# A change to a kernel

A Trainium2 kernel in Tile. Each change is traced through the code before it is run; then its result is given, and at the end why.

## The inputs

From the reference program:

~~~python
D_MODEL = 1024
BATCH = 1
SEQ = 256
DEPTH = 2
HEAD_DIM = 64
HEADS_A = 8
HEADS_B = 8
HEADS_C = 8
WIDTH = HEADS_A * HEAD_DIM
N_BRANCH = 3
ROPE_DIM = HEAD_DIM // 4
ROPE_THETA = 500000.0
MOBA_BLOCK = 256
MOBA_TOPK = 3
MOBA_Q_CHUNK = 32
IDX_HEADS = 8
IDX_DIM = 64
DSA_TOPK_MAX = 256
Q_BLOCK = 128
RMS_EPS = 1e-6
SECTION_SIZES = (
    WIDTH, WIDTH, WIDTH, WIDTH,
    WIDTH, WIDTH, WIDTH, WIDTH,
    WIDTH, WIDTH, WIDTH, WIDTH,
    IDX_HEADS * IDX_DIM, IDX_DIM, IDX_HEADS,
    HEADS_C,
    N_BRANCH * D_MODEL,
)
D_IN = sum(SECTION_SIZES)
SPLIT_POINTS = tuple(int(v) for v in np.cumsum(SECTION_SIZES)[:-1])
GRID_W = 64
CTX_LEN = 256
N_FOURIER_GROUPS = 4
FOURIER_GROUP_DIM = D_MODEL // 8
FOURIER_WIDTH = N_FOURIER_GROUPS * FOURIER_GROUP_DIM
N_SGU_HEADS = 4
SGU_HEAD_DIM = D_MODEL // 8
SGU_WIDTH = N_SGU_HEADS * SGU_HEAD_DIM
CHUNK = 128
EVEN_IN_WIDTH = FOURIER_WIDTH + 2 * SGU_WIDTH
EVEN_OUT_WIDTH = FOURIER_WIDTH + SGU_WIDTH
NA_HEADS = 16
def setup_inputs(seed=0):
    out = dict(first_inputs(seed))
    for name, value in second_inputs(seed + 1).items():
        if name != "x":
            out[name + "_2"] = value
    return out
def setup_inputs(seed=0):
    import zlib
    import numpy as np
    out = dict(_drawn_inputs(seed))
    spreads = {}
    factors = {'norm_gain': 3.842,
     'even_b_s_2': 3.418,
     'odd_q_g_2': 8.0,
     'odd_k_g_2': 8.0,
     'odd_rpb_2': 38.052,
     'ffn_conv_b_2': 8.0}
    for name, (base, spread) in spreads.items():
        noise = np.random.default_rng([zlib.crc32(name.encode()), seed]).standard_normal(out[name].shape)
        drawn = base * np.exp(spread * noise) if base else spread * noise
        out[name] = __import__('jax').numpy.asarray(drawn.astype(out[name].dtype))
    for name, factor in factors.items():
        out[name] = (out[name] * factor).astype(out[name].dtype)
    return out
~~~

## The kernel

This version passes the check below.

~~~python
from contextlib import ExitStack
import numpy as np
import concourse.bass as bass
import concourse.tile as tile
from concourse import mybir
from concourse._compat import with_exitstack
F32 = mybir.dt.float32
F32R = mybir.dt.float32r
I32 = mybir.dt.int32
AF = mybir.ActivationFunctionType
ALU = mybir.AluOpType
AX = mybir.AxisListType
PSUM = bass.MemoryType.PSUM
P = 128
D = 1024
S = 256
KD = D // P
NEG = -1e30
BIG = 3.0e38
FF = 2816
NF = FF // P
NH = NF // 2
EPS = 1e-6
_C = {}
_CN = 0
def _col(name, n):
    global _CN
    _C[name] = (_CN, n)
    _CN += n
for _n, _w in (
    ("ident", 128), ("cos", 32), ("sin", 32), ("m0", 128), ("m1", 256), ("tri", 128), ("ones", 128),
    ("win", 64), ("chan", 256), ("tokc", 512), ("toks", 512),
):
    _col(_n, _w)
_C1 = _C["chan"][0]
def shape_constants():
    c = {n: np.zeros((P, w), np.float64) for n, (_, w) in _C.items()}
    p = np.arange(P)
    c["ident"][:] = np.eye(P)
    inv = np.power(np.float32(500000.0), -np.arange(0, 16, 2, dtype=np.float32) / np.float32(16))
    ang = (np.arange(S, dtype=np.float32)[:, None] * inv[None, :]).astype(np.float32).astype(np.float64)
    for t in range(2):
        a = ang[t * P:(t + 1) * P]
        c["cos"][:, t * 16:t * 16 + 16] = np.concatenate([np.cos(a), np.cos(a)], 1)
        c["sin"][:, t * 16:t * 16 + 16] = np.concatenate([-np.sin(a), np.sin(a)], 1)
    c["m0"][:] = np.where(p[None, :] <= p[:, None], 0.0, NEG)
    c["m1"][:] = np.where(np.arange(S)[None, :] <= p[:, None] + P, 0.0, NEG)
    c["tri"][:] = (p[:, None] <= p[None, :]).astype(np.float64)
    c["ones"][:] = 1.0
    qc = p % 64
    start = np.clip(qc - 8, 0, 48)[:, None]
    kc = np.arange(64)[None, :]
    c["win"][:] = np.where((kc >= start) & (kc < start + 16), 0.0, NEG)
    w = 2 * np.pi * np.outer(p, p) / P
    c["chan"][:, :P] = np.cos(w)
    c["chan"][:, P:] = np.sin(w)
    tt = np.arange(S)
    w = 2 * np.pi * np.outer(tt, tt) / S
    o = 1.0 / np.sqrt(S * P)
    for t in range(2):
        c["tokc"][:, t * S:(t + 1) * S] = np.cos(w[t * P:(t + 1) * P]) * o
        c["toks"][:, t * S:(t + 1) * S] = -np.sin(w[t * P:(t + 1) * P]) * o
    return np.concatenate([c[n] for n in _C], 1).astype(np.float32)
_V = {}
_VN = 0
for _n, _w in (
    ("ng0", 8), ("ng1", 8), ("n1g0", 8), ("n1g1", 8), ("n2g0", 8), ("n2g1", 8),
    ("c", 16), ("qg", 1), ("kg", 1),
    ("cw00", 22), ("cw01", 22), ("cw02", 22), ("cb0", 22),
    ("cw10", 22), ("cw11", 22), ("cw12", 22), ("cb1", 22),
):
    _V[_n] = (_VN, _w)
    _VN += _w
@with_exitstack
def tile_model(ctx: ExitStack, tc: tile.TileContext, A: dict, out: bass.AP, dbg=None):
    nc = tc.nc
    PE, ACT, DVE, POOL, SP = nc.tensor, nc.scalar, nc.vector, nc.gpsimd, nc.sync
    cp = ctx.enter_context(tc.tile_pool(name="cp", bufs=1))
    wp = ctx.enter_context(tc.tile_pool(name="wp", bufs=1))
    sp = ctx.enter_context(tc.tile_pool(name="sp", bufs=1))
    dp = ctx.enter_context(tc.tile_pool(name="dp", bufs=1, space=bass.MemoryType.DRAM))
    pm = ctx.enter_context(tc.tile_pool(name="pm", bufs=1, space=PSUM))
    px = ctx.enter_context(tc.tile_pool(name="px", bufs=1, space=PSUM))
    turn = [None]
    def ps_mm(name):
        if turn[0] is not None:
            turn[0] += 1
            if turn[0] % 4 == 0:
                return px.tile([P, 512], F32, tag="x", bufs=1, name=name)
        return pm.tile([P, 512], F32, tag="mm", bufs=3, name=name)
    def ps_at(name):
        return pm.tile([P, 512], F32, tag="at", bufs=2, name=name)
    def ps_tr(name):
        return pm.tile([P, 512], F32, tag="tr", bufs=2, name=name)
    cst = cp.tile([P, _C1], F32, name="cst")
    vec = cp.tile([P, _VN], F32, name="vec")
    x_sb = cp.tile([P, 2, D], F32, name="x_sb")
    SP.dma_start(x_sb, A["x"].rearrange("(t p) d -> p t d", p=P))
    SP.dma_start(vec, A["vec"])
    SP.dma_start(cst, A["cst"][:, :_C1])
    def C(name, a=0, b=None):
        o, w = _C[name]
        return cst[:, o + a:o + (w if b is None else b)]
    def C2(t, name, a=0, b=None):
        o, w = _C[name]
        return t[:, o - _C1 + a:o - _C1 + (w if b is None else b)]
    def V(name, a=0, b=None):
        o, w = _V[name]
        return vec[:, o + a:o + (w if b is None else b)]
    ident = C("ident")
    uid = [0]
    def nm(s):
        uid[0] += 1
        return f"{s}{uid[0]}"
    def piece(src):
        _, nk, cn = src.shape
        raw = wp.tile([P, nk, cn], F32, tag="raw", bufs=3, name=nm("raw"))
        SP.dma_start(raw, src)
        hi = wp.tile([P, nk, cn], F32R, tag="whi", bufs=5, name=nm("whi"))
        lo = wp.tile([P, nk, cn], F32R, tag="wlo", bufs=5, name=nm("wlo"))
        ACT.activation(hi, raw, AF.Copy)
        DVE.tensor_sub(lo, raw, hi.bitcast(F32))
        return hi, lo, nk
    filler = [None]
    def fill(n=1):
        for _ in range(n):
            if filler[0] is not None and next(filler[0], 0) == 0:
                filler[0] = None
    def chunk(src, step=2):
        kt = src.shape[1]
        return [piece(src[:, k:min(k + step, kt), :]) for k in range(0, kt, step)]
    def mm_tok(ps, pieces, xh, xl, tsl):
        kt = sum(n for _, _, n in pieces)
        k = 0
        for hi, lo, nk in pieces:
            for i in range(nk):
                PE.matmul(ps, xh[:, k, tsl], hi[:, i, :], start=k == 0, stop=False)
                PE.matmul(ps, xh[:, k, tsl], lo[:, i, :], start=False, stop=False)
                PE.matmul(ps, xl[:, k, tsl], hi[:, i, :], start=False, stop=k == kt - 1)
                k += 1
    def mm_feat(ps, pieces, m, xh, xl):
        kt = sum(n for _, _, n in pieces)
        k = 0
        msl = slice(m * P, (m + 1) * P)
        for hi, lo, nk in pieces:
            for i in range(nk):
                PE.matmul(ps, hi[:, i, msl], xh[:, k, :], start=k == 0, stop=False)
                PE.matmul(ps, hi[:, i, msl], xl[:, k, :], start=False, stop=False)
                PE.matmul(ps, lo[:, i, msl], xh[:, k, :], start=False, stop=k == kt - 1)
                k += 1
    def rsqrt(v, n):
        i = sp.tile([P, n], I32, tag="rni", bufs=2, name=nm("rsi"))
        y = sp.tile([P, n], F32, tag="rny", bufs=4, name=nm("rsy"))
        t = sp.tile([P, n], F32, tag="rnt", bufs=2, name=nm("rst"))
        DVE.tensor_scalar(i, v.bitcast(I32), 1, None, op0=ALU.arith_shift_right)
        DVE.tensor_scalar(y.bitcast(I32), i, -1.0, float(0x5F3759DF), op0=ALU.mult, op1=ALU.add)
        for _ in range(3):
            DVE.tensor_mul(t, y, y)
            DVE.scalar_tensor_tensor(t, t, -0.5, v, op0=ALU.mult, op1=ALU.mult)
            DVE.scalar_tensor_tensor(y, t, 1.5, y, op0=ALU.add, op1=ALU.mult)
        return y
    class Row:
        def __init__(self, ap):
            self.ap = ap
            self.ss = None
        def square(self, n):
            if n == 0:
                self.ss = sp.tile([P, 2], F32, tag="rss", bufs=8, name=nm("rss"))
                self.u = sp.tile([P, 1], F32, tag="rsu", bufs=8, name=nm("rsu"))
            junk = sp.tile([P, 512], F32, tag="t512", bufs=4, name=nm("junk"))
            ACT.activation(junk, self.ap[:, n * 512:n * 512 + 512], AF.Square, accum_out=self.ss[:, n:n + 1])
            if n == 0:
                DVE.tensor_scalar(self.u, self.ss[:, 0:1], 1.0 / D, EPS, op0=ALU.mult, op1=ALU.add)
        def rstd(self):
            v = sp.tile([P, 1], F32, tag="rsv", bufs=4, name=nm("rsv"))
            w = sp.tile([P, 1], F32, tag="rsw", bufs=4, name=nm("rsw"))
            i = sp.tile([P, 1], I32, tag="rsi", bufs=4, name=nm("rsi"))
            y = sp.tile([P, 1], F32, tag="rsy", bufs=4, name=nm("rsy"))
            t = sp.tile([P, 1], F32, tag="rst", bufs=4, name=nm("rst"))
            DVE.scalar_tensor_tensor(v, self.ss[:, 1:2], 1.0 / D, self.u, op0=ALU.mult, op1=ALU.add)
            DVE.tensor_scalar(i, v.bitcast(I32), 1, None, op0=ALU.arith_shift_right)
            DVE.tensor_scalar(y.bitcast(I32), i, -1.0, float(0x5F3759DF), op0=ALU.mult, op1=ALU.add)
            DVE.tensor_scalar_mul(w, v, -0.5)
            for _ in range(3):
                DVE.scalar_tensor_tensor(t, y, w, y, op0=ALU.mult, op1=ALU.mult)
                DVE.scalar_tensor_tensor(y, t, 1.5, y, op0=ALU.add, op1=ALU.mult)
            return y
        def norm_T(self, gains, shifts, hh, hl, o):
            y = self.rstd()
            xs = sp.tile([P, D], F32, tag="big", bufs=2, name=nm("xs"))
            DVE.tensor_scalar_mul(xs, self.ap, y)
            for g in range(2):
                ps = ps_tr(nm("pT"))
                f = sp.tile([P, 4, P], F32, tag="t512", bufs=4, name=nm("hf"))
                for i in range(4):
                    k = 4 * g + i
                    PE.transpose(ps[:, i * P:(i + 1) * P], xs[:, k * P:(k + 1) * P], ident)
                for i in range(4):
                    k = 4 * g + i
                    if shifts is None:
                        ACT.activation(f[:, i, :], ps[:, i * P:(i + 1) * P], AF.Copy, scale=gains[:, k:k + 1])
                    else:
                        ACT.activation(f[:, i, :], ps[:, i * P:(i + 1) * P], AF.Identity, scale=gains[:, k:k + 1],
                                       bias=shifts[:, k:k + 1])
                hd = hh[:, 4 * g:4 * g + 4, o:o + P]
                DVE.tensor_copy(hd, f)
                DVE.tensor_sub(hl[:, 4 * g:4 * g + 4, o:o + P], f, hd.bitcast(F32))
    def split_to(hi, lo, src):
        ACT.activation(hi, src, AF.Copy)
        DVE.tensor_sub(lo, src, hi.bitcast(F32))
    modd = dp.tile([2, 2, 6 * D], F32, name="modd")
    def ada(layer, pool, cs):
        for g in range(6):
            s0 = g * 1024
            bias = pool.tile([P, 256], F32, tag="adab", bufs=1, name=nm("adab"))
            for j in range(4):
                SP.dma_start(bias[32 * j:32 * j + 2, :],
                             A["ada_b"][layer:layer + 1, s0 + j * 256:s0 + j * 256 + 256].broadcast_to([2, 256]))
            ps = px.tile([P, 512], F32, tag="x", bufs=1, name=nm("pada"))
            for k in range(KD):
                raw = pool.tile([P, 1024], F32, tag="adaw", bufs=2, name=nm("adaw"))
                SP.dma_start(raw, A["ada_w"][layer, g, :, k, :])
                for j in range(4):
                    PE.matmul(ps[32 * j:32 * j + 2, 0:256], cs[:, 2 * k:2 * k + 2], raw[:, j * 256:j * 256 + 256],
                              start=k == 0, stop=k == KD - 1, tile_position=(0, 32 * j))
                if k == KD - 1:
                    row = pool.tile([P, 256], F32, tag="adar", bufs=1, name=nm("adar"))
                    for j in range(4):
                        r = slice(32 * j, 32 * j + 2)
                        DVE.scalar_tensor_tensor(row[r, :], ps[r, 0:256], 0.5, bias[r, :], op0=ALU.mult, op1=ALU.add)
                        SP.dma_start(modd[layer, :, s0 + j * 256:s0 + j * 256 + 256], row[r, :])
                yield 1
    def block1(pa):
        fb = pa.tile([P, 2, 8], F32, name="fb")
        for l in range(2):
            SP.dma_start(fb[:, l, :], A["fbias"][l:l + 1, :].broadcast_to([P, 8]))
        one = pa.tile([P, 1], F32, name="one")
        DVE.memset(one, 1.0)
        cs = pa.tile([P, 16], F32, name="cs")
        ACT.activation(cs, V("c"), AF.Tanh, scale=0.5)
        DVE.scalar_tensor_tensor(cs, cs, 1.0, V("c"), op0=ALU.add, op1=ALU.mult)
        def rope(q3, t):
            h = q3.shape[1]
            tmp = pa.tile([P, 8, 16], F32, tag="rope", bufs=2, name=nm("rope"))[:, :h, :]
            cos = C("cos", t * 16, t * 16 + 16).unsqueeze(1).broadcast_to([P, h, 16])
            sin = C("sin", t * 16, t * 16 + 16).unsqueeze(1).broadcast_to([P, h, 16])
            DVE.tensor_mul(tmp[:, :, 0:8], q3[:, :, 8:16], sin[:, :, 0:8])
            DVE.tensor_mul(tmp[:, :, 8:16], q3[:, :, 0:8], sin[:, :, 8:16])
            DVE.tensor_mul(q3[:, :, 0:16], q3[:, :, 0:16], cos)
            DVE.tensor_add(q3[:, :, 0:16], q3[:, :, 0:16], tmp)
        def layer(l, hT, done):
            W = A["w_in"][l]
            hh, hl = hT
            def tok(t):
                return slice(t * P, (t + 1) * P)
            def heads_T(pieces, kind, scale, dst):
                for t in range(2):
                    ps = ps_mm(nm("pq"))
                    mm_tok(ps, pieces, hh, hl, tok(t))
                    ps2 = None
                    if kind in ("q", "k"):
                        qs = pa.tile([P, 8, 66], F32, tag="qs", bufs=2, name=nm("qs"))
                        ACT.activation(qs[:, :, 0:64], ps.rearrange("p (h d) -> p h d", h=8), AF.Copy, scale=scale)
                        ci = cum[:, t, :].unsqueeze(2)
                        if kind == "q":
                            POOL.memset(qs[:, :, 64:65], 1.0)
                            DVE.tensor_copy(qs[:, :, 65:66], ci)
                        else:
                            DVE.tensor_scalar_mul(qs[:, :, 64:65], ci, -1.0)
                            POOL.memset(qs[:, :, 65:66], 1.0)
                        for g in range(2):
                            ps2 = ps_tr(nm("pqT"))
                            for h in range(4):
                                PE.transpose(ps2[:66, h * P:(h + 1) * P], qs[:, g * 4 + h, :], ident)
                            DVE.tensor_copy(dst[:, g * 4:g * 4 + 4, tok(t)],
                                            ps2[:66, :].rearrange("p (h t) -> p h t", h=4))
                    else:
                        qs = pa.tile([P, 512], F32, tag="qs", bufs=2, name=nm("qs"))
                        ACT.activation(qs, ps, AF.Copy, scale=scale)
                        rope(qs.rearrange("p (h d) -> p h d", h=8), t)
                        ps2 = ps_tr(nm("pqT"))
                        for h in range(4):
                            PE.transpose(ps2[:, h * P:(h + 1) * P], qs[:, h * P:(h + 1) * P], ident)
                        DVE.tensor_copy(dst[:, :, tok(t)], ps2.rearrange("p (h t) -> p h t", h=4))
                fill()
            def values(pieces):
                v = pa.tile([P, 2, 512], F32, tag="v", bufs=2, name=nm("v"))
                for t in range(2):
                    ps = ps_mm(nm("pv"))
                    mm_tok(ps, pieces, hh, hl, tok(t))
                    ACT.activation(v[:, t, :], ps, AF.Copy)
                fill()
                return v
            def gates(pieces):
                g = pa.tile([P, 4, S], F32, tag="g", bufs=2, name=nm("g"))
                for m in range(0, 4, 2):
                    ps = ps_mm(nm("pg"))
                    mm_feat(ps[:, :S], pieces, m, hh, hl)
                    mm_feat(ps[:, S:], pieces, m + 1, hh, hl)
                    th = sp.tile([P, 512], F32, tag="t512", bufs=4, name=nm("th"))
                    ACT.activation(th, ps, AF.Tanh, scale=0.5)
                    DVE.scalar_tensor_tensor(g[:, m:m + 2, :].rearrange("p a t -> p (a t)"), th, 1.0, ps,
                                             op0=ALU.add, op1=ALU.mult)
                fill()
                return g
            def attend(qT, kT, v, g, mask0, mask1, oh, ol):
                wide = len(qT.shape) == 3 and qT.shape[1] == 8
                for hp in range(4):
                    mx = pa.tile([P, 4], F32, tag="mx", bufs=3, name=nm("mx"))
                    sm_ = pa.tile([P, 4], F32, tag="sum", bufs=3, name=nm("sum"))
                    pr = []
                    for j in range(2):
                        h = 2 * hp + j
                        if wide:
                            q_, k_ = qT[:, h, :], kT[:, h, :]
                        else:
                            q_, k_ = qT[64 * j:64 * j + 64, hp, :], kT[64 * j:64 * j + 64, hp, :]
                        ps = ps_at(nm("psc"))
                        PE.matmul(ps[:, 0:128], q_[:, 0:128], k_[:, 0:128], start=True, stop=True)
                        PE.matmul(ps[:, 128:384], q_[:, 128:256], k_, start=True, stop=True)
                        s_ = pa.tile([P, 384], F32, tag="s", bufs=3, name=nm("s"))
                        DVE.tensor_tensor_reduce(s_[:, 0:128], ps[:, 0:128], mask0, -1.0, BIG, ALU.add, ALU.min,
                                                 mx[:, 2 * j:2 * j + 1])
                        DVE.tensor_tensor_reduce(s_[:, 128:384], ps[:, 128:384], mask1, -1.0, BIG, ALU.add, ALU.min,
                                                 mx[:, 2 * j + 1:2 * j + 2])
                        for q, sl in ((0, slice(0, 128)), (1, slice(128, 384))):
                            ACT.activation(s_[:, sl], s_[:, sl], AF.Exp, scale=-1.0,
                                           bias=mx[:, 2 * j + q:2 * j + q + 1],
                                           accum_out=sm_[:, 2 * j + q:2 * j + q + 1])
                        pr.append(s_)
                    DVE.reciprocal(sm_, sm_)
                    pT = []
                    for j in range(2):
                        for q, sl in ((0, slice(0, 128)), (1, slice(128, 384))):
                            DVE.tensor_scalar_mul(pr[j][:, sl], pr[j][:, sl], sm_[:, 2 * j + q:2 * j + q + 1])
                        ps = ps_tr(nm("ppT"))
                        for b in range(3):
                            PE.transpose(ps[:, b * P:(b + 1) * P], pr[j][:, b * P:(b + 1) * P], ident)
                        t_ = pa.tile([P, 384], F32, tag="pT", bufs=3, name=nm("pT"))
                        ACT.activation(t_, ps[:, :384], AF.Copy)
                        pT.append(t_)
                    po = ps_at(nm("po"))
                    for j in range(2):
                        h = 2 * hp + j
                        PE.matmul(po[64 * j:64 * j + 64, 0:256], v[:, 0, h * 64:h * 64 + 64], pT[j][:, 0:256],
                                  start=True, stop=False)
                    for j in range(2):
                        h = 2 * hp + j
                        PE.matmul(po[64 * j:64 * j + 64, 128:256], v[:, 1, h * 64:h * 64 + 64], pT[j][:, 256:384],
                                  start=False, stop=True)
                    o = pa.tile([P, S], F32, tag="t256", bufs=4, name=nm("o"))
                    DVE.tensor_mul(o, po[:, :S], g[:, hp, :])
                    split_to(oh[:, hp, :], ol[:, hp, :], o)
            qki = pa.tile([P, 8, S], F32, tag="qk", bufs=3, name=nm("qki"))
            qi, ki = qki[:, 0:4, :], qki[:, 4, :]
            heads_T(chunk(W[12]), "rope", 1.0, qi)
            sw = chunk(A["w_sm"][l], 8)
            ps = ps_mm(nm("psm"))
            mm_feat(ps[:, :S], sw, 0, hh, hl)
            smT = pa.tile([P, S], F32, tag="t256", bufs=4, name=nm("smT"))
            ACT.activation(smT, ps[:, :S], AF.Copy)
            sm = pa.tile([P, 2, P], F32, tag="sm", name=nm("sm"))
            ps = ps_tr(nm("psm"))
            for t in range(2):
                PE.transpose(ps[:, tok(t)], smT[:, tok(t)], ident)
            DVE.tensor_copy(sm, ps[:, :S])
            wi = pa.tile([P, 2, 8], F32, tag="wi", name=nm("wi"))
            DVE.tensor_scalar_mul(wi, sm[:, :, 64:72], float(np.float32(8 ** -0.5 * 64 ** -0.5)))
            z = pa.tile([P, 2, 8], F32, tag="z", name=nm("z"))
            lf = pa.tile([P, 2, 8], F32, tag="lf", name=nm("lf"))
            az = pa.tile([P, 2, 8], F32, tag="az", name=nm("az"))
            DVE.tensor_tensor(z, sm[:, :, 72:80], fb[:, l, :].unsqueeze(1).broadcast_to([P, 2, 8]), op=ALU.add)
            DVE.tensor_scalar_min(lf, z, 0.0)
            DVE.scalar_tensor_tensor(az, lf, -2.0, z, op0=ALU.mult, op1=ALU.add)
            ACT.activation(az, az, AF.Exp, scale=-1.0)
            ACT.activation(az, az, AF.Ln, bias=one)
            DVE.tensor_sub(lf, lf, az)
            cum = pa.tile([P, 2, 8], F32, tag="cum", name=nm("cum"))
            ps = ps_tr(nm("pcum"))
            PE.matmul(ps[:, 0:8], C("tri"), lf[:, 0, :], start=True, stop=True)
            PE.matmul(ps[:, 8:16], C("ones"), lf[:, 0, :], start=True, stop=False)
            PE.matmul(ps[:, 8:16], C("tri"), lf[:, 1, :], start=False, stop=True)
            DVE.tensor_copy(cum, ps[:, 0:16])
            ps = ps_tr(nm("pki"))
            for t in range(2):
                rope(sm[:, t:t + 1, 0:16], t)
                dup = pa.tile([P, P], F32, tag="dup", bufs=2, name=nm("dup"))
                DVE.tensor_copy(dup[:, 0:64], sm[:, t, 0:64])
                DVE.tensor_copy(dup[:, 64:128], sm[:, t, 0:64])
                PE.transpose(ps[:, tok(t)], dup, ident)
            DVE.tensor_copy(ki, ps[:, :S])
            sel = []
            for t in range(2):
                n = (t + 1) * P
                cm = C("m0") if t == 0 else C("m1")
                acc = pa.tile([P, n], F32, tag=f"acc{t}", name=nm("acc"))
                DVE.memset(acc, 0.0)
                for h in range(8):
                    hs = slice(64 * (h % 2), 64 * (h % 2) + 64)
                    ps = ps_at(nm("pix"))[:, :n]
                    PE.matmul(ps, qi[hs, h // 2, tok(t)], ki[hs, :n], start=True, stop=True)
                    r = pa.tile([P, S], F32, tag="t256", bufs=4, name=nm("r"))[:, :n]
                    ACT.activation(r, ps, AF.Relu)
                    DVE.scalar_tensor_tensor(acc, r, wi[:, t, h:h + 1], acc, op0=ALU.mult, op1=ALU.add)
                DVE.tensor_add(acc, acc, cm)
                cur = acc
                for r in range(8):
                    m8 = pa.tile([P, 8], F32, tag="m8", bufs=2, name=nm("m8"))
                    DVE.max(m8, cur)
                    nxt = pa.tile([P, S], F32, tag="wk", bufs=2, name=nm("wk"))[:, :n]
                    DVE.match_replace(nxt, m8, cur, -BIG)
                    cur = nxt
                sl = pa.tile([P, n], F32, tag=f"sel{t}", name=nm("sel"))
                DVE.tensor_tensor(sl, cur, acc, op=ALU.is_equal)
                DVE.scalar_tensor_tensor(sl, sl, NEG, cm, op0=ALU.mult, op1=ALU.min)
                sel.append(sl)
            outs = []
            mh = ml = None
            for b in range(3):
                if b < 2:
                    qk = pa.tile([P, 8, S], F32, tag="qk", bufs=3, name=nm("qk"))
                    qT, kT = qk[:, 0:4, :], qk[:, 4:8, :]
                    heads_T(chunk(W[4 * b]), "rope", 0.125, qT)
                    heads_T(chunk(W[4 * b + 1]), "rope", 1.0, kT)
                else:
                    qT = pa.tile([P, 8, S], F32, tag="qk", bufs=3, name=nm("qT"))[:66]
                    kT = pa.tile([P, 8, S], F32, tag="qk", bufs=3, name=nm("kT"))[:66]
                    heads_T(chunk(W[4 * b]), "q", 0.125, qT)
                    heads_T(chunk(W[4 * b + 1]), "k", 1.0, kT)
                v = values(chunk(W[4 * b + 2]))
                g = gates(chunk(W[4 * b + 3]))
                oh = pa.tile([P, 4, S], F32R, tag="oh", bufs=2, name=nm("oh"))
                ol = pa.tile([P, 4, S], F32R, tag="ol", bufs=2, name=nm("ol"))
                m0, m1 = (sel[0], sel[1]) if b == 1 else (C("m0"), C("m1"))
                attend(qT, kT, v, g, m0, m1, oh, ol)
                outs.append((oh, ol))
                if dbg is not None and l == 0:
                    for hp in range(4):
                        o = pa.tile([P, S], F32, tag="t256", bufs=4, name=nm("dbgo"))
                        DVE.tensor_add(o, oh[:, hp, :].bitcast(F32), ol[:, hp, :].bitcast(F32))
                        SP.dma_start(dbg["o"][b, hp], o)
                if b == 0:
                    mac = pa.tile([P, KD, S], F32, tag="mac", name=nm("mac"))
                merge_from = {0: [], 1: [0], 2: [1, 2]}[b]
                for n in merge_from:
                    if n == 2:
                        mh = pa.tile([P, KD, S], F32R, tag="qk", bufs=3, name=nm("mh"))
                        ml = pa.tile([P, KD, S], F32R, tag="qk", bufs=3, name=nm("ml"))
                    for c2 in range(2):
                        pcs = chunk(W[13 + 2 * n + c2])
                        ths = []
                        for m in range(0, 4, 2):
                            ps = ps_mm(nm("pmg"))
                            mm_feat(ps[:, :S], pcs, m, hh, hl)
                            mm_feat(ps[:, S:], pcs, m + 1, hh, hl)
                            th = pa.tile([P, 512], F32, tag="mth", bufs=3, name=nm("mth"))
                            ACT.activation(th, ps, AF.Tanh, scale=0.5)
                            ths.append(th)
                        fill()
                        pcs = chunk(A["w_branch"][l, n, c2])
                        for m in range(0, 4, 2):
                            k = c2 * 4 + m
                            ps = ps_mm(nm("py"))
                            mm_feat(ps[:, :S], pcs, m, outs[n][0], outs[n][1])
                            mm_feat(ps[:, S:], pcs, m + 1, outs[n][0], outs[n][1])
                            th = ths[m // 2]
                            mk = mac[:, k:k + 2, :].rearrange("p a t -> p (a t)")
                            if n == 0:
                                DVE.scalar_tensor_tensor(mk, th, 1.0, ps, op0=ALU.add, op1=ALU.mult)
                            else:
                                DVE.scalar_tensor_tensor(th, th, 1.0, ps, op0=ALU.add, op1=ALU.mult)
                                DVE.tensor_add(mk, mk, th)
                            if n == 2:
                                split_to(mh[:, k:k + 2, :].rearrange("p a t -> p (a t)"),
                                         ml[:, k:k + 2, :].rearrange("p a t -> p (a t)"), mk)
                        fill()
            for c2 in range(2):
                pcs = chunk(A["w_out"][l, c2])
                for t in range(2):
                    ps = ps_mm(nm("pw"))
                    mm_tok(ps, pcs, mh, ml, tok(t))
                    xs = xr[t].ap[:, c2 * 512:c2 * 512 + 512]
                    DVE.scalar_tensor_tensor(xs, ps, 0.25, xs, op0=ALU.mult, op1=ALU.add)
                    xr[t].square(c2)
                    if c2 == 1:
                        done(t)
                fill()
        def h_tiles():
            return (pa.tile([P, KD, S], F32R, tag="hh", name=nm("hh")), pa.tile([P, KD, S], F32R, tag="hl", name=nm("hl")))
        def steps():
            yield from ada(0, pa, cs)
            yield from ada(1, pa, cs)
        filler[0] = steps()
        hT = h_tiles()
        for t in range(2):
            for n in range(2):
                xr[t].square(n)
            xr[t].norm_T(V("ng0"), None, hT[0], hT[1], t * P)
        fill(2)
        nxt = []
        def done0(t):
            if not nxt:
                nxt.append(h_tiles())
            xr[t].norm_T(V("ng1"), None, nxt[0][0], nxt[0][1], t * P)
        def done1(t):
            y = xr[t].rstd()
            for n in range(2):
                xs = xr[t].ap[:, n * 512:n * 512 + 512]
                DVE.scalar_tensor_tensor(xs, xs, y, fg[:, n * 512:n * 512 + 512], op0=ALU.mult, op1=ALU.mult)
                xr[t].square(n)
        layer(0, hT, done0)
        fill(4)
        fg = pa.tile([P, D], F32, name="fg")
        SP.dma_start(fg, A["final_gain"][0:1, :].broadcast_to([P, D]))
        layer(1, nxt[0], done1)
        fill(1000)
    xr = [Row(x_sb[:, t, :]) for t in range(2)]
    with tc.tile_pool(name="pa", bufs=1, reuse_waits="tile") as pa:
        block1(pa)
    turn[0] = 0
    if dbg is not None:
        SP.dma_start(dbg["x1"].rearrange("(t p) d -> p t d", p=P), x_sb)
    b2 = ctx.enter_context(tc.tile_pool(name="b2", bufs=1, reuse_waits="tile"))
    c_sb = b2.tile([P, 2, D], F32, name="c_sb")
    SP.dma_start(c_sb, A["ctx"].rearrange("(t p) d -> p t d", p=P))
    mod = b2.tile([P, 2, 2, 48], F32, name="mod")
    def load_mod(l):
        for s in range(2):
            SP.dma_start(mod[:, l, s, :], modd[l, s].rearrange("(k p) -> p k", p=P), allow_slow_non_contiguous=True)
    def load_gates(pool, l, i, ss):
        o = (2 + 3 * i) * D
        gb = pool.tile([P, len(ss), D], F32, name=nm("gb"))
        for s in ss:
            SP.dma_start(gb[:, s, :], modd[l, s:s + 1, o:o + D].broadcast_to([P, D]))
        return gb
    def gain(l, s, i, g):
        t = b2.tile([P, 8], F32, name=nm("gain"))
        DVE.scalar_tensor_tensor(t, mod[:, l, s, 24 * i + 8:24 * i + 16], 1.0, g, op0=ALU.add, op1=ALU.mult)
        return t, mod[:, l, s, 24 * i:24 * i + 8]
    rows = [Row(c_sb[:, 0, :]), Row(c_sb[:, 1, :]), xr[0], xr[1]]
    def residual(ps, t, n, gb, half, done=None):
        gs = gb[:, 0 if t >= 2 else 1, n * 512:n * 512 + 512]
        r = rows[t].ap[:, n * 512:n * 512 + 512]
        tmp = sp.tile([P, 512], F32, tag="t512", bufs=4, name=nm("res"))
        DVE.scalar_tensor_tensor(tmp, ps, half, gs, op0=ALU.mult, op1=ALU.mult)
        DVE.tensor_add(r, r, tmp)
        if done is not None:
            rows[t].square(n)
            if n == 1:
                done(t)
    gains = {}
    class Normed:
        def __init__(self, l, i, g):
            self.key, self.g, self.hh = (l, i), g, None
        def __call__(self, t):
            if self.hh is None:
                self.hh = b2.tile([P, KD, 512], F32R, tag="hh", name=nm("hh"))
                self.hl = b2.tile([P, KD, 512], F32R, tag="hl", name=nm("hl"))
            l, i = self.key
            s = 0 if t >= 2 else 1
            if (l, i, s) not in gains:
                gains[l, i, s] = gain(l, s, i, V(self.g))
            ga, sh = gains[l, i, s]
            rows[t].norm_T(ga, sh, self.hh, self.hl, t * P)
    def even(pb, hn, done):
        T = 512
        gb = load_gates(pb, 0, 0, (0, 1))
        hh, hl = hn.hh, hn.hl
        W = A["even_in"]
        dft = pb.tile([P, _CN - _C1], F32, name="dft")
        SP.dma_start(dft, A["cst"][:, _C1:])
        bs = pb.tile([P, 4, P], F32, name="bs")
        SP.dma_start(bs, A["even_bs"][0:1, :].broadcast_to([P, 512]).rearrange("p (g q) -> p g q", g=4))
        ws = pb.tile([P, 4, P], F32, name="ws")
        SP.dma_start(ws, A["even_ws"])
        def gelu2(dst, ps, n):
            sq = sp.tile([P, 512], F32, tag="t512", bufs=4, name=nm("gq"))[:, :n]
            ACT.activation(sq, ps, AF.Square)
            DVE.tensor_scalar(sq, sq, 0.044715, 1.0, op0=ALU.mult, op1=ALU.add)
            DVE.tensor_mul(sq, sq, ps)
            ACT.activation(sq, sq, AF.Tanh, scale=float(np.sqrt(2 / np.pi)))
            DVE.scalar_tensor_tensor(dst, sq, 1.0, ps, op0=ALU.add, op1=ALU.mult)
        vn = pb.tile([P, 4, 512], F32, name="vn")
        pcs = chunk(W[2])
        for t in range(4):
            ps = ps_mm(nm("pev"))
            mm_tok(ps, pcs, hh, hl, slice(t * P, t * P + P))
            gelu2(vn[:, t, :], ps, 512)
            sq = sp.tile([P, 512], F32, tag="t512", bufs=4, name=nm("vq"))
            ACT.activation(sq, vn[:, t, :], AF.Square)
            ss = sp.tile([P, 4], F32, tag="vss", bufs=2, name=nm("vss"))
            DVE.tensor_reduce(ss, sq.rearrange("p (g c) -> p g c", g=4), AX.X, ALU.add)
            DVE.tensor_scalar(ss, ss, 1.0 / P, 4 * EPS, op0=ALU.mult, op1=ALU.add)
            y = rsqrt(ss, 4)
            v3 = vn[:, t, :].rearrange("p (g c) -> p g c", g=4)
            DVE.tensor_mul(v3, v3, y.unsqueeze(2).broadcast_to([P, 4, P]))
        fT = pb.tile([P, 4, T], F32, name="fT")
        pcs = chunk(W[0])
        for m in range(4):
            ps = ps_mm(nm("pef"))
            mm_feat(ps, pcs, m, hh, hl)
            ACT.activation(fT[:, m, :], ps, AF.Copy)
        uT = pb.tile([P, 4, T], F32, name="uT")
        pcs = chunk(W[1])
        for m in range(4):
            ps = ps_mm(nm("peu"))
            mm_feat(ps, pcs, m, hh, hl)
            gelu2(uT[:, m, :], ps, T)
        ah = pb.tile([P, KD, T], F32R, name="ah")
        al = pb.tile([P, KD, T], F32R, name="al")
        for s in range(2):
            for g in range(4):
                ab = pb.tile([P, 2, 256], F32, tag="ab", bufs=2, name=nm("ab"))
                ps = ps_tr(nm("pab"))
                for t in range(2):
                    PE.matmul(ps[:, t * 256:t * 256 + 256], fT[:, g, (2 * s + t) * P:(2 * s + t + 1) * P], C2(dft, "chan"),
                              start=True, stop=True)
                ACT.activation(ab, ps, AF.Copy)
                pa_ = ps_at(nm("pfa"))[:, :S]
                for t in range(2):
                    PE.matmul(pa_, ab[:, t, 0:128], C2(dft, "tokc", t * S, t * S + S), start=t == 0, stop=False)
                    PE.matmul(pa_, ab[:, t, 128:256], C2(dft, "toks", t * S, t * S + S), start=False, stop=t == 1)
                sl = slice(s * S, s * S + S)
                ACT.activation(ah[:, g, sl], pa_, AF.Copy)
                DVE.tensor_sub(al[:, g, sl], pa_, ah[:, g, sl].bitcast(F32))
        for t in range(4):
            sl = slice(t * P, t * P + P)
            ps = ps_tr(nm("psg"))
            for g in range(4):
                PE.matmul(ps[:, g * P:g * P + P], vn[:, t, g * P:g * P + P], ws[:, g, :], start=True, stop=True)
            b_ = sp.tile([P, 4, P], F32, tag="t512", bufs=4, name=nm("sg"))
            DVE.tensor_add(b_, ps.rearrange("p (g q) -> p g q", g=4), bs)
            DVE.scalar_tensor_tensor(b_, b_, 0.5, uT[:, :, sl], op0=ALU.mult, op1=ALU.mult)
            split_to(ah[:, 4:8, sl], al[:, 4:8, sl], b_)
        for n in range(2):
            pcs = chunk(A["even_out"][n])
            for t in range(4):
                ps = ps_mm(nm("peo"))
                mm_tok(ps, pcs, ah, al, slice(t * P, t * P + P))
                residual(ps, t, n, gb, 1.0, done)
    def ffn(l, pf, ss, hn, done):
        seg = len(ss)
        T = S * seg
        base = 0 if seg == 2 else S
        toks = range(4) if seg == 2 else (2, 3)
        gb = load_gates(pf, l, 1, (0, 1) if seg == 2 else (0,))
        hh, hl = hn.hh[:, :, base:], hn.hl[:, :, base:]
        up, down = A["ffn_up"][l], A["ffn_down"][l]
        def seg3(t):
            return t.rearrange("p (s t) -> p s t", s=seg)
        for half in range(2):
            gh = pf.tile([P, NH, T], F32R, tag="gh", name=nm("gh"))
            gl = pf.tile([P, NH, T], F32R, tag="gl", name=nm("gl"))
            pcs = None
            for i in range(NH):
                m = half * NH + i
                if m % 2 == 0 or pcs is None:
                    pcs = chunk(up[m // 2])
                pg = ps_mm(nm("pfg"))[:, :T]
                mm_feat(pg, pcs, m % 2, hh, hl)
                pv = ps_mm(nm("pfv"))[:, :T]
                mm_feat(pv, pcs, 2 + m % 2, hh, hl)
                g = sp.tile([P, 512], F32, tag="t512", bufs=4, name=nm("fg"))[:, :T]
                th = sp.tile([P, 512], F32, tag="t512", bufs=4, name=nm("ft"))[:, :T]
                ACT.activation(g, pg, AF.Identity, scale=V(f"cw{l}1", m, m + 1), bias=V(f"cb{l}", m, m + 1))
                g3, p3 = seg3(g), seg3(pg)
                DVE.scalar_tensor_tensor(g3[:, :, 1:S], p3[:, :, 0:S - 1], V(f"cw{l}0", m, m + 1), g3[:, :, 1:S],
                                         op0=ALU.mult, op1=ALU.add)
                DVE.scalar_tensor_tensor(g3[:, :, 0:S - 1], p3[:, :, 1:S], V(f"cw{l}2", m, m + 1), g3[:, :, 0:S - 1],
                                         op0=ALU.mult, op1=ALU.add)
                ACT.activation(th, g, AF.Tanh, scale=0.5)
                DVE.scalar_tensor_tensor(g, th, 1.0, g, op0=ALU.add, op1=ALU.mult)
                DVE.tensor_mul(g, g, pv)
                split_to(gh[:, i, :], gl[:, i, :], g)
            for n in range(2):
                acc = {t: ps_mm(nm("pfd")) for t in toks}
                def step(t, k, hi, lo, i):
                    tsl = slice(t * P - base, t * P - base + P)
                    PE.matmul(acc[t], gh[:, k, tsl], hi[:, i, :], start=k == 0, stop=False)
                    PE.matmul(acc[t], gh[:, k, tsl], lo[:, i, :], start=False, stop=False)
                    PE.matmul(acc[t], gl[:, k, tsl], hi[:, i, :], start=False, stop=k == NH - 1)
                k, last = 0, []
                for hi, lo, nk in chunk_iter(down[half, n]):
                    for i in range(nk):
                        if k >= 4:
                            last.append((k, hi, lo, i))
                        else:
                            for t in toks:
                                step(t, k, hi, lo, i)
                        k += 1
                for t in toks:
                    for a in last:
                        step(t, *a)
                    residual(acc[t], t, n, gb, 0.5, done if half == 1 else None)
    def chunk_iter(src, step=2):
        kt = src.shape[1]
        for k in range(0, kt, step):
            yield piece(src[:, k:min(k + step, kt), :])
    def odd(po, hn, done):
        T = 512
        gb = load_gates(po, 1, 0, (0,))
        hh, hl = hn.hh, hn.hl
        W = A["odd_qkv"]
        qg = po.tile([P, 1], F32, name="qg")
        DVE.tensor_scalar_mul(qg, V("qg"), 0.125)
        qT = po.tile([P, 8, S], F32, name="oqT")
        kT = po.tile([P, 8, T], F32, name="okT")
        v = po.tile([P, 4, D], F32, name="ov")
        oh = po.tile([P, 8, S], F32R, name="ooh")
        ol = po.tile([P, 8, S], F32R, name="ool")
        bias = po.tile([P, 3, 512], F32, name="obias")
        POOL.memset(bias, 0.0)
        win = C("win").unsqueeze(1).broadcast_to([P, 4, 64])
        rp = A["rpb"]
        def qk(ci, toks, g, dst, o):
            pcs = chunk(W[ci])
            c2 = ci % 2
            for t in toks:
                ps = ps_mm(nm("poq"))
                mm_tok(ps, pcs, hh, hl, slice(t * P, t * P + P))
                sq = sp.tile([P, 512], F32, tag="t512", bufs=4, name=nm("oq"))
                ACT.activation(sq, ps, AF.Square)
                ss = sp.tile([P, 8], F32, tag="oss", bufs=2, name=nm("oss"))
                DVE.tensor_reduce(ss, sq.rearrange("p (h d) -> p h d", h=8), AX.X, ALU.add)
                DVE.tensor_scalar(ss, ss, 1.0 / 64, EPS, op0=ALU.mult, op1=ALU.add)
                y = rsqrt(ss, 8)
                DVE.tensor_mul(sq.rearrange("p (h d) -> p h d", h=8), ps.rearrange("p (h d) -> p h d", h=8),
                               y.unsqueeze(2).broadcast_to([P, 8, 64]))
                p2 = ps_tr(nm("poT"))
                for h in range(4):
                    PE.transpose(p2[:, h * P:(h + 1) * P], sq[:, h * P:(h + 1) * P], ident)
                ACT.activation(dst[:, c2 * 4:c2 * 4 + 4, t * P - o:t * P - o + P],
                               p2.rearrange("p (h t) -> p h t", h=4), AF.Copy, scale=g)
        def vals(ci):
            pcs = chunk(W[ci])
            c2 = ci % 2
            for t in range(4):
                ps = ps_mm(nm("pov"))
                mm_tok(ps, pcs, hh, hl, slice(t * P, t * P + P))
                ACT.activation(v[:, t, c2 * 512:c2 * 512 + 512], ps, AF.Copy)
        nb = [0]
        def attend(hp):
            pT = []
            for j in range(2):
                h = 2 * hp + j
                t_ = po.tile([P, 4, S], F32, tag="opT", bufs=2, name=nm("opT"))
                pT.append(t_)
                for q in range(2):
                    ps = ps_at(nm("pos"))
                    PE.matmul(ps, qT[64 * j:64 * j + 64, hp, q * P:q * P + P], kT[64 * j:64 * j + 64, hp, :],
                              start=True, stop=True)
                    rb = po.tile([P, 160], F32, tag="orb", bufs=3, name=nm("orb"))
                    for r in range(2):
                        off = h * 465 + 464 - (10 - 2 * q - r) * 31 - 78
                        SP.dma_start(rb[64 * r:64 * r + 64, 0:157], bass.AP(rp.tensor, off, [[1, 64], [1, 157]]))
                    b_ = bias[:, nb[0] % 3, :]
                    nb[0] += 1
                    POOL.tensor_tensor(b_[:, 256:512].rearrange("p (i c) -> p i c", i=4),
                                       bass.AP(rb.tensor, rb.offset + 156, [list(rb.ap[0]), [-31, 4], [-1, 64]]), win, op=ALU.add)
                    s_ = po.tile([P, 512], F32, tag="os", bufs=3, name=nm("os"))
                    mx = po.tile([P, 2], F32, tag="omx", bufs=4, name=nm("omx"))
                    DVE.tensor_tensor_reduce(s_, ps, b_, -1.0, BIG, ALU.add, ALU.min, mx[:, 0:1])
                    ACT.activation(s_, s_, AF.Exp, scale=-1.0, bias=mx[:, 0:1], accum_out=mx[:, 1:2])
                    DVE.reciprocal(mx[:, 1:2], mx[:, 1:2])
                    DVE.tensor_scalar_mul(s_, s_, mx[:, 1:2])
                    p2 = ps_tr(nm("popT"))
                    for b in range(4):
                        PE.transpose(p2[:, b * P:(b + 1) * P], s_[:, b * P:(b + 1) * P], ident)
                    ACT.activation(t_[:, :, q * P:q * P + P], p2.rearrange("p (b t) -> p b t", b=4), AF.Copy)
            pp = ps_at(nm("poo"))
            for b in range(4):
                for j in range(2):
                    h = 2 * hp + j
                    PE.matmul(pp[64 * j:64 * j + 64, 0:S], v[:, b, h * 64:h * 64 + 64], pT[j][:, b, :],
                              start=b == 0, stop=b == 3)
            ACT.activation(oh[:, hp, :], pp[:, :S], AF.Copy)
            DVE.tensor_sub(ol[:, hp, :], pp[:, :S], oh[:, hp, :].bitcast(F32))
        for c2 in range(2):
            qk(2 + c2, range(4), V("kg"), kT, 0)
            qk(c2, (2, 3), qg, qT, S)
            vals(4 + c2)
            for hp in range(4):
                attend(4 * c2 + hp)
        for n in range(2):
            pcs = chunk(A["odd_o"][n])
            for t in (2, 3):
                ps = ps_mm(nm("poo"))
                mm_tok(ps, pcs, oh, ol, slice(t * P - S, t * P - S + P))
                residual(ps, t, n, gb, 1.0, done)
    for l in range(2):
        load_mod(l)
    def dump(n):
        if dbg is not None:
            SP.dma_start(dbg["x" + n].rearrange("(t p) d -> p t d", p=P), x_sb)
            if "c" + n in dbg:
                SP.dma_start(dbg["c" + n].rearrange("(t p) d -> p t d", p=P), c_sb)
    def store(t):
        SP.dma_start(out[(t - 2) * P:(t - 1) * P, :], rows[t].ap)
    h0 = Normed(0, 0, "n1g0")
    for t in range(4):
        if t < 2:
            for n in range(2):
                rows[t].square(n)
        h0(t)
    h1 = Normed(0, 1, "n2g0")
    with tc.tile_pool(name="pb", bufs=1, reuse_waits="tile") as pb:
        even(pb, h0, h1)
    dump("2")
    h2 = Normed(1, 0, "n1g1")
    with tc.tile_pool(name="pf", bufs=1, reuse_waits="tile") as pf:
        ffn(0, pf, (1, 0), h1, h2)
    dump("3")
    h3 = Normed(1, 1, "n2g1")
    with tc.tile_pool(name="po", bufs=1, reuse_waits="tile") as po:
        odd(po, h2, h3)
    dump("4")
    with tc.tile_pool(name="pg", bufs=1, reuse_waits="tile") as pg:
        ffn(1, pg, (0,), h3, store)
def _tiles(w, cn=512):
    k, n = w.shape
    return w.reshape(k // P, P, n // cn, cn).transpose(2, 1, 0, 3)
def _columns(v):
    return v.reshape(-1, P).T
def lay_out(i):
    i = {n: np.asarray(a) for n, a in i.items()}
    o = {"x": i["x"][0], "ctx": i["ctx_2"][0], "fbias": i["forget_bias"], "final_gain": i["final_gain"][None]}
    w = i["w_in"]
    o["w_in"] = np.stack([np.concatenate([_tiles(w[l][:, :6656]), _tiles(w[l][:, 6736:])]) for l in range(2)])
    sm = np.zeros((2, D, P), np.float32)
    sm[:, :, :80] = w[:, :, 6656:6736]
    o["w_sm"] = np.stack([_tiles(sm[l], P)[0] for l in range(2)])
    o["w_branch"] = np.stack([np.stack([_tiles(i["w_branch"][l, n]) for n in range(3)]) for l in range(2)])
    o["w_out"] = np.stack([_tiles(i["w_out"][l]) for l in range(2)])
    o["ada_w"] = i["ada_w_2"].reshape(2, KD, P, 6, 1024).transpose(0, 3, 2, 1, 4)
    o["ada_b"] = i["ada_b_2"]
    o["even_in"] = _tiles(i["even_w_in_2"][0])
    o["even_out"] = _tiles(i["even_w_out_2"][0])
    o["even_ws"] = i["even_w_s_2"][0].transpose(2, 0, 1)
    o["even_bs"] = i["even_b_s_2"].reshape(1, 512)
    o["odd_qkv"] = _tiles(i["odd_w_qkv_2"][0])
    o["odd_o"] = _tiles(i["odd_w_o_2"][0])
    o["rpb"] = i["odd_rpb_2"][0, :, ::-1, ::-1].reshape(16, 465)
    up = i["ffn_w_up_2"].reshape(2, KD, P, 2, NH, 256)
    o["ffn_up"] = up.transpose(0, 4, 2, 1, 3, 5).reshape(2, NH, P, KD, 512)
    dn = i["ffn_w_down_2"].reshape(2, 2, NH, P, 2, 512)
    o["ffn_down"] = dn.transpose(0, 1, 4, 3, 2, 5)
    v = np.concatenate(
        [_columns(i["norm_gain"][0]), _columns(i["norm_gain"][1]),
         _columns(i["norm1_g_2"][0]), _columns(i["norm1_g_2"][1]),
         _columns(i["norm2_g_2"][0]), _columns(i["norm2_g_2"][1]),
         np.stack([_columns(i["c_2"][0]), _columns(i["c_ctx_2"])], 2).reshape(P, 16),
         np.tile(i["odd_q_g_2"][0], 2)[:, None], np.tile(i["odd_k_g_2"][0], 2)[:, None]]
        + [_columns(a) for l in range(2)
           for a in (*i["ffn_conv_w_2"][l], i["ffn_conv_b_2"][l])], 1)
    o["vec"] = v
    o["cst"] = shape_constants()
    return {n: np.ascontiguousarray(a) for n, a in o.items()}
def kernel(**inputs):
    import concourse.bacc as _bacc
    from concourse.bass_utils import run_bass_kernel_spmd as _run
    nc = _bacc.Bacc("TRN2", target_bir_lowering=False, num_devices=1)
    arrays, aps = {}, {}
    for name, a in lay_out(inputs).items():
        arrays[f"in_{name}"] = a
        aps[name] = nc.dram_tensor(f"in_{name}", a.shape, mybir.dt.from_np(a.dtype), kind="ExternalInput").ap()
    out = nc.dram_tensor("out", (S, D), F32, kind="ExternalOutput").ap()
    with tile.TileContext(nc) as tc:
        tile_model(tc, aps, out)
    r = _run(nc, [arrays], core_ids=[0])
    return r.results[0]["out"].reshape(1, S, D)
~~~

## The check

Each version is built for the chip and then run in the instruction-level simulator with its race detector on. The run must end, and the outputs must be finite and agree with the reference within bounds. A version can fail by a data race, a semaphore race, a deadlock, NaN or inf, wrong values, a read of memory that it has not written, or a refusal by the build. The simulator fills memory that was never written with NaN and refuses most reads of bytes that still belong to an earlier tile. Tile gives a tile its slot at its first write; tiles of one tag take their slots in the order in which the code first writes them, while other ready work may be reordered; a deadlock over slots is found when the kernel is built. The race detector takes semaphore waits and drains, with what follows from them, as order. Queue order serves between TensorE's matmuls and transposes, except in the row-tile case below; on another engine it does not order a compute instruction's write after an earlier compute instruction's read, whatever the distance. It also counts as data races, when nothing orders them, two engines on one PSUM bank and 32-partition quadrant, reads included; two matmuls from different row tiles of one tiling mode into one bank and quadrant; and two Pool instructions in which different Q7 cores both read or both write the same 16 partitions, the cores being counted from each operand's start partition. A wait on an engine's compute instruction covers its earlier compute instructions. Most reads of SBUF or PSUM bytes last written under another tensor's name are refused, padding included.

## Change 1, to the kernel above

~~~diff
--- before.py
+++ after.py
@@ -88,6 +88,8 @@
             if turn[0] % 4 == 0:
                 return px.tile([P, 512], F32, tag="x", bufs=1, name=name)
         return pm.tile([P, 512], F32, tag="mm", bufs=3, name=name)
+    def ps_x(name):
+        return px.tile([P, 512], F32, tag="x", bufs=1, name=name)
     def ps_at(name):
         return pm.tile([P, 512], F32, tag="at", bufs=2, name=name)
     def ps_tr(name):
@@ -107,6 +109,7 @@
     def V(name, a=0, b=None):
         o, w = _V[name]
         return vec[:, o + a:o + (w if b is None else b)]
+    cs = cp.tile([P, 16], F32, name="cs")
     ident = C("ident")
     uid = [0]
     def nm(s):
@@ -209,14 +212,14 @@
         ACT.activation(hi, src, AF.Copy)
         DVE.tensor_sub(lo, src, hi.bitcast(F32))
     modd = dp.tile([2, 2, 6 * D], F32, name="modd")
-    def ada(layer, pool, cs):
+    def ada(layer, pool, bank):
         for g in range(6):
             s0 = g * 1024
             bias = pool.tile([P, 256], F32, tag="adab", bufs=1, name=nm("adab"))
             for j in range(4):
                 SP.dma_start(bias[32 * j:32 * j + 2, :],
                              A["ada_b"][layer:layer + 1, s0 + j * 256:s0 + j * 256 + 256].broadcast_to([2, 256]))
-            ps = px.tile([P, 512], F32, tag="x", bufs=1, name=nm("pada"))
+            ps = bank(nm("pada"))
             for k in range(KD):
                 raw = pool.tile([P, 1024], F32, tag="adaw", bufs=2, name=nm("adaw"))
                 SP.dma_start(raw, A["ada_w"][layer, g, :, k, :])
@@ -236,7 +239,6 @@
             SP.dma_start(fb[:, l, :], A["fbias"][l:l + 1, :].broadcast_to([P, 8]))
         one = pa.tile([P, 1], F32, name="one")
         DVE.memset(one, 1.0)
-        cs = pa.tile([P, 16], F32, name="cs")
         ACT.activation(cs, V("c"), AF.Tanh, scale=0.5)
         DVE.scalar_tensor_tensor(cs, cs, 1.0, V("c"), op0=ALU.add, op1=ALU.mult)
         def rope(q3, t):
@@ -487,10 +489,7 @@
                 fill()
         def h_tiles():
             return (pa.tile([P, KD, S], F32R, tag="hh", name=nm("hh")), pa.tile([P, KD, S], F32R, tag="hl", name=nm("hl")))
-        def steps():
-            yield from ada(0, pa, cs)
-            yield from ada(1, pa, cs)
-        filler[0] = steps()
+        filler[0] = ada(0, pa, ps_x)
         hT = h_tiles()
         for t in range(2):
             for n in range(2):
@@ -646,6 +645,8 @@
         gb = load_gates(pf, l, 1, (0, 1) if seg == 2 else (0,))
         hh, hl = hn.hh[:, :, base:], hn.hl[:, :, base:]
         up, down = A["ffn_up"][l], A["ffn_down"][l]
+        if l == 0:
+            filler[0] = ada(1, pf, ps_at)
         def seg3(t):
             return t.rearrange("p (s t) -> p s t", s=seg)
         for half in range(2):
@@ -672,6 +673,7 @@
                 DVE.scalar_tensor_tensor(g, th, 1.0, g, op0=ALU.add, op1=ALU.mult)
                 DVE.tensor_mul(g, g, pv)
                 split_to(gh[:, i, :], gl[:, i, :], g)
+                fill()
             for n in range(2):
                 acc = {t: ps_mm(nm("pfd")) for t in toks}
                 def step(t, k, hi, lo, i):
@@ -688,10 +690,15 @@
                             for t in toks:
                                 step(t, k, hi, lo, i)
                         k += 1
+                fill(4)
+                if half == 1 and n == 1 and filler[0] is not None:
+                    fill(1000)
+                    load_mod(1)
                 for t in toks:
                     for a in last:
                         step(t, *a)
                     residual(acc[t], t, n, gb, 0.5, done if half == 1 else None)
+                fill(4)
     def chunk_iter(src, step=2):
         kt = src.shape[1]
         for k in range(0, kt, step):
@@ -787,8 +794,7 @@
                 ps = ps_mm(nm("poo"))
                 mm_tok(ps, pcs, oh, ol, slice(t * P - S, t * P - S + P))
                 residual(ps, t, n, gb, 1.0, done)
-    for l in range(2):
-        load_mod(l)
+    load_mod(0)
     def dump(n):
         if dbg is not None:
             SP.dma_start(dbg["x" + n].rearrange("(t p) d -> p t d", p=P), x_sb)
~~~

### Trace

1. The diff, hunk by hunk.
- `ps_x(name)` is added: pool `px`, tag "x", one PSUM bank, bufs=1.
- `cs`, [P,16] F32, is allocated from `cp`, and its `pa` allocation is removed.
- `ada(layer, pool, bank)` takes its PSUM tile from `bank(nm("pada"))`. Its SBUF tags adab, adaw and adar come from the pool passed.
- Block 1's filler is only `ada(0, pa, ps_x)`.
- In `ffn`, `l == 0` sets `filler[0] = ada(1, pf, ps_at)`, tag "at", two banks.
- `fill()` follows each `i` of the up projection. `fill(4)` comes before and after the token loop of each `n`. A conditional block runs `fill(1000)` and `load_mod(1)`.
- The loop `for l in range(2): load_mod(l)` becomes `load_mod(0)`.

2. `cs` in `cp`. It is first written by `ACT.activation(cs, V("c"), AF.Tanh, scale=0.5)` in block1, then updated by DVE. The reads are `cs[:, 2 * k:2 * k + 2]` in both ada passes. `cp` lives for the whole kernel, so the second pass, after `pa` closes, still reads bytes written under that name. The tile adds at most one padded slot to `cp` and leaves `pa`. This move is sound.

3. `ada(0)` in block1. It runs 6 groups of 8 `k`, 48 yields, with the same tile shapes and bank as before. Does it finish before `load_mod(0)`? `fill(1000)` at the end of `block1` drains it, and the 49th `next` returns the default 0 and sets `filler[0]` to None. Every `modd[0]` row is therefore issued first, and Tile tracks the DRAM tile `modd` into the load. That order holds.

4. PSUM during ffn(0). `ps_at` has no other user in `ffn`; the next ones are in `odd`. One ada group holds one "at" bank across several fills, and the group's last step reads it with four `scalar_tensor_tensor` instructions. The banks for `pg`, `pv` and `acc` are "mm" (3) and "x" (1), and ada no longer takes "x". Four live `acc` tiles take four consecutive `ps_mm` turns, which are three "mm" and one "x" whatever the phase. No cycle of slots appears. DVE's read of the "at" bank follows its matmuls through Tile's dependencies. The four matmuls per `k` are column tiles `(0, 32*j)` with K=128, each writing its own quadrant, so no two row tiles meet in a bank.

5. Operands of the new matmuls in pf. `raw` is F32 [P,1024], written whole by DMA; `cs` is F32. The outputs start at partitions 0, 32, 64 and 96, matching `tile_position`. `bias[r, :]` and `row[r, :]` are read only on the written rows 32j and 32j+1. All are legal.

6. Space. pf holds gb 8 KiB, gh and gl 22 KiB each, and now adaw 8 KiB, adab 1 KiB and adar 1 KiB: about 62 KiB. b2 holds c_sb 8, hh 16, hl 16 and mod 0.75: about 41 KiB. cp, wp and sp come to roughly 82 KiB (wp: raw 12, whi and wlo 40; sp: big 8, t512 8; cp about 12.5). The sum is near 185 KiB against the roughly 208 KiB usable by the Trainium skill's SBUF page. This is more than 5 KiB clear.

7. The guard is the next question: `if half == 1 and n == 1 and filler[0] is not None`. Is the generator still alive there? The `next` calls are counted by hand. `ada(1)` yields 6 × 8 = 48 times, and `even` calls no `fill`.
- Half 0, i = 0: call 1. i = 5: call 6. i = 10: call 11 (NH = 22 // 2 = 11).
- Half 0, n = 0: `fill(4)` brings 15. The closing `fill(4)` stands at the level of `for t in toks`, so it runs once and brings 19.
- Half 0, n = 1: 23, then 27.
- Half 1, eleven `i`: 38.
- Half 1, n = 0: 42, then 46.
- Half 1, n = 1, the `fill(4)` before the guard: calls 47 and 48 receive yields, call 49 finds the generator ended.

8. What call 49 does. `fill` has `if filler[0] is not None and next(filler[0], 0) == 0: filler[0] = None`. Yields give 1, so calls 1 to 48 keep it. Call 49 gets the default 0 and sets None. The fourth trip sees None and does nothing. The guard is then reached with `filler[0] is None`, so its body is skipped, and `load_mod(1)` with it. The earlier visits (half 0, or n = 0) fail the first two terms.

9. Is `load_mod(1)` issued elsewhere? The bottom now has only `load_mod(0)`, and ffn(1) makes no filler, so the guard is false there too. The `modd[1]` rows are fully computed and written to DRAM, since the row work of `k == KD - 1` precedes the 48th yield, but nothing copies them to `mod[:, 1, ...]`.

10. Who reads those bytes? With half = 1 and n = 1, `residual` runs `rows[t].square(1)` and `done(t)`, which is `h2 = Normed(1, 0, "n1g1")`. For t = 0, s = 1, it calls `gain(1, 1, 0, V("n1g1"))`, which reads `mod[:, 1, 1, 8:16]` through DVE; `norm_T` then uses the shift `mod[:, 1, 1, 0:8]`. Later `h3` reads `mod[:, 1, 0, 24:48]`. `mod` is one [P,2,2,48] tile, and only its `[:, 0, ...]` half was written, by `load_mod(0)`.

11. What the bytes hold. `b2` opens after `pa` closes, so `mod` lies where `pa` tiles very probably stood. Bytes last written under a pa tile's name make the read refused; if a byte was never written at all, it holds the NaN fill. Both are reads of memory this tile never received. The build has no printed reason to stop, since the tile itself has a first write and its slot.

12. Remaining places. `load_gates(po, 1, 0, (0,))` and `load_gates(pg, 1, 1, (0,))` read `modd[1]` from DRAM, whose writes are traced earlier in ffn(0). These are complete. The h1 reads in ffn(0) use `gains` of layer 0, written by `load_mod(0)`. They stand.

13. Weighing. The new bank, the moved `cs` and the added SBUF all close. The one fault is certain on every schedule, because it is settled while Python traces the code: 46 calls plus the `fill(4)` exhaust 48 yields just before the guard, and the layer-1 modulation load is never emitted. The first thing expected is the DVE instruction in `gain(1, 1, 0, ...)` reading the unwritten half of `mod`. The forecast is an invalid read of unwritten or stale memory.

Verdict before the run: it reads memory that it has not written, or goes out of bounds (chance of passing: 3 in 100).

### Result

The version read memory that it had not written, or went out of bounds.

~~~text
RuntimeError: Attempt to read data for sbuf tensor mod_7556 (id: 1152) accessed memory that's potentially conflicting with
  - hl729_3805 (line 491, id: 581)
~~~

## Trying a fix

Steps 7 to 10 of the trace found it. `mod_7556` is `mod`, whose layer-1 half was never loaded; `hl729_3805` at line 491 is the `pa` tile `hl` from `h_tiles`, whose bytes remain there. `load_mod(1)` must not depend on the filler still being alive.

~~~diff
--- before.py
+++ after.py
@@ -692,5 +692,5 @@
                         k += 1
                 fill(4)
-                if half == 1 and n == 1 and filler[0] is not None:
+                if l == 0 and half == 1 and n == 1:
                     fill(1000)
                     load_mod(1)
~~~

The guard now rests on loop values alone, so `ffn(0)` emits `load_mod(1)` exactly once, before `done` can call `gain(1, 1, 0, ...)`. By then all 48 steps are traced and `fill(1000)` does nothing. In `ffn(1)` the guard is false. No tile or byte is added. The remaining risk is a fault in the new second `ada` pass that the refused read hid; its banks and dependencies show none. Chance of passing: 91 in 100.

The patched version passed the check.

The run confirms that loading `mod[:, 1, ...]` under a guard on `l`, `half` and `n` (`l` is an argument of `ffn`, not a loop value) cures the fault, and that no second fault lay behind it in the simulator; the patched version was not run on a chip. The patch gives up nothing: `ada(1, pf, ps_at)` still runs inside `ffn(0)`, and `fill(1000)` stays as an idle drain. The bank choice and the move of `cs` were tested only together with the rest.

## Why change 1 failed

The deciding rule comes from the check: most reads of SBUF or PSUM bytes last written under another tensor's name are refused, and this read is one of them. That the refused read is the one in `gain(1, 1, 0, ...)` is likely, as the message names no instruction. Before the change, `for l in range(2): load_mod(l)` loaded both halves of `mod` unconditionally. By the code a chip would be harmed: it would use leftover bytes as layer 1's gains and shifts (not run).

The trace in hindsight. The forecast was right. Steps 7 and 8 decided it: the recount again gives 46 calls, then 47, 48 and the exhausting 49th just before the guard. Three details are false. Step 3 says "`fill(1000)` at the end of `block1` drains it"; block 1 makes 2 + 27 + 4 + 27 = 60 calls before that, so `ada(0)` already ends at call 49, inside layer 1, and the order claimed there still holds. Step 10 says "`h3` reads `mod[:, 1, 0, 24:48]`"; `gain` with i = 1 reads 32:40 and 24:32, so 24:40. Step 12 says "The h1 reads in ffn(0) use `gains` of layer 0"; `h1` is called in `even` as `done`, and `ffn(0)` reads only its finished `hn.hh` and `hn.hl`. Step 11 guessed the placement as "very probably" over `pa` tiles and left open refusal or NaN; the run settles it as a refusal over an `hl` tile of `pa`, since the line given is the `return` of `h_tiles`.

To carry over. When required work is hung on a background generator still being alive, count its yields against every call up to the guard, including the call directly above it, and check that the work is still emitted when the generator has just ended.
